# A change to a kernel

A Trainium2 kernel in raw Bass. Each change is traced through the code before it is run; then its result is given, and at the end why.

## The inputs

From the reference program:

~~~python
D_MODEL = 1024
BATCH = 1
SEQ = 512
DEPTH = 4
CTX_LEN = 256
GRID_W = 64
N_MIXERS = 3
EPS = 1e-6
GDN_HEAD_DIM = 128
GDN_QK_HEADS = D_MODEL // GDN_HEAD_DIM
GDN_V_HEADS = 2 * GDN_QK_HEADS
GDN_KEY_DIM = GDN_QK_HEADS * GDN_HEAD_DIM
GDN_VAL_DIM = GDN_V_HEADS * GDN_HEAD_DIM
GDN_CONV_DIM = 2 * GDN_KEY_DIM + GDN_VAL_DIM
GDN_IN_DIM = GDN_CONV_DIM + GDN_VAL_DIM + 4 * GDN_V_HEADS
GDN_CONV_WIDTH = 4
GDN_CHUNK = 64
LRU_WIDTH = D_MODEL
LRU_BLOCKS = 8
LRU_BLOCK = LRU_WIDTH // LRU_BLOCKS
LRU_CONV_WIDTH = 4
LRU_C = 8.0
ATT_HEAD_DIM = 64
ATT_Q_HEADS = D_MODEL // ATT_HEAD_DIM
ATT_KV_HEADS = ATT_Q_HEADS // 4
ATT_GROUP = ATT_Q_HEADS // ATT_KV_HEADS
ATT_Q_DIM = ATT_Q_HEADS * ATT_HEAD_DIM
ATT_KV_DIM = ATT_KV_HEADS * ATT_HEAD_DIM
ATT_IN_DIM = 2 * ATT_Q_DIM + 2 * ATT_KV_DIM
ATT_WINDOW = 128
ATT_BLOCK = 128
ROPE_BASE = 10000.0
N_GDN_LAYERS = (DEPTH + 2) // 3
N_LRU_LAYERS = (DEPTH + 1) // 3
N_ATT_LAYERS = DEPTH // 3
~~~

The reference program's inputs, by name, type and shape:

~~~text
x: float32 [1, 512, 1024]
c: float32 [1, 1024]
ctx: float32 [1, 256, 1024]
c_ctx: float32 [1024]
ada_w: float32 [4, 1024, 3072]
ada_b: float32 [4, 3072]
norm_pre: float32 [4, 1024]
norm_post: float32 [4, 1024]
gdn_w_in: float32 [2, 1024, 6208]
gdn_conv_w: float32 [2, 4, 4096]
gdn_a_log: float32 [2, 2, 16]
gdn_dt_bias: float32 [2, 2, 16]
gdn_g_norm: float32 [2, 128]
gdn_w_out: float32 [2, 2048, 1024]
lru_w_in: float32 [1, 1024, 2048]
lru_conv_w: float32 [1, 4, 1024]
lru_conv_b: float32 [1, 1024]
lru_w_ra: float32 [1, 2, 8, 128, 128]
lru_b_ra: float32 [1, 2, 1024]
lru_w_ri: float32 [1, 2, 8, 128, 128]
lru_b_ri: float32 [1, 2, 1024]
lru_lam: float32 [1, 2, 1024]
lru_w_out: float32 [1, 1024, 1024]
att_w_in: float32 [1, 1024, 2560]
att_sinks: float32 [1, 16]
att_w_out: float32 [1, 1024, 1024]
~~~

## The kernel

This version passes the check below. Parts that the changes do not touch are left out, as marked.

~~~python
from contextlib import ExitStack
import numpy as np
import concourse.bass as bass
from concourse import mybir
F32 = mybir.dt.float32
U32 = mybir.dt.uint32
BF16 = mybir.dt.bfloat16
ACT = mybir.ActivationFunctionType
ALU = mybir.AluOpType
AX = mybir.AxisListType
ds = bass.ds
D = 1024
P = 128
KD = D // P
SEQ, CTX = 512, 256
T = CTX + SEQ
NT = T // P
CT = CTX // P
DEPTH = 4
EPS = 1e-6
# ... lines 21 to 27 left out
LNEXP = "natural_log_exp_and_others"
BIG = 1e30
LAYERS_RUN = DEPTH
def shape_constants():
    r = np.arange(P)
    ident = np.eye(P)
    ones = np.ones((P, P))
# ... lines 35 to 52 left out
    for lv in range(LEVELS):
        blk = r >> lv
        for par in range(2):
            cols = blk[blk % 2 == par]
# ... lines 57 to 60 left out
class Sig:
    def __init__(self, env, name, per=1, step=1, loops=1):
        if name not in env.counted:
            sem = env.ctx.enter_context(env.nc.semaphore(name))
            env.counted[name] = [sem, per * step]
            env.raised.append((sem, per * step))
        entry = env.counted[name]
        self.sem, self.base = entry
        self.per, self.step, self.n = per, step, 0
        entry[1] += loops * per * step
    def at(self, h, k=None):
        k = self.per if k is None else k
        return h * (self.per * self.step) + (self.base + k * self.step)
    def next(self, h):
        self.n = self.n % self.per + 1
        return self.at(h, self.n)
def hold(env, eng):
    eng.sem_inc(env.held, 1)
# ... lines 79 to 83 left out
def build(nc, a):
    ctx = ExitStack()
    with ctx:
        env = Env()
        env.raised = []
        env.nc, env.ctx, env.a, env.counted = nc, ctx, a, {}
        sb = lambda n, s, d=F32: ctx.enter_context(nc.sbuf_tensor(n, s, d))
        env.cst = sb("cst", [P, CST_W])
        env.mask = sb("mask", [P, MASK_W], U32)
        env.vec = sb("vec", [P, 5, P])
        env.mod = sb("mod", [P, DEPTH, 24, 2])
        env.amul = sb("amul", [P, DEPTH, KD, 2])
        env.gmul = sb("gmul", [P, DEPTH, KD, 2])
        env.stat = sb("stat", [P, 8, 16])
        env.epsc = sb("epsc", [P, 4])
        env.identb = sb("identb", [P, P], BF16)
        env.x = sb("x", [P, NT, D])
        env.hT = sb("hT", [P, KD, T])
        env.W = sb("W", [P, 6, KD, P])
        arena_bytes = (nc.sbuf_bytes_remaining() if callable(nc.sbuf_bytes_remaining) else nc.sbuf_bytes_remaining) - 256
        arena_bytes = arena_bytes // 64 * 64
        env.arena_w = arena_bytes // 4
        env.arena = sb("arena", [P, env.arena_w])
        env.ps = ctx.enter_context(nc.psum_tensor("ps", [P, 8, 512], F32))
        env.ident, env.ones, env.upper, env.lower, env.cap_f, env.cap_b, env.perm = (
            env.cst[:, i * P:(i + 1) * P] for i in range(7))
        env.cos, env.sin = (env.cst[:, 7 * P + i * SEQ:7 * P + (i + 1) * SEQ] for i in range(2))
        env.band = env.cst[:, 7 * P + 2 * SEQ:]
        env.m4 = env.mask[:].rearrange("p (two l c) -> p two l c", two=2, l=LEVELS)
        env.held = ctx.enter_context(nc.semaphore("held"))
# ... lines 114 to 121 stand in the diff
            elif l % 3 == 1:
                phases.append(lru_phase(env, l))
# ... lines 124 to 130 stand in the diff
                    eng.sem_inc(sem, first)
            for n, ph in enumerate(phases):
                if kind in ph:
                    ph[kind](eng)
                if n + 1 < len(phases):
# ... lines 136 to 173 left out
def start_phase(env):
    a = env.a
    v = carve(env, ADA_ARENA)
    env.ada_wsem = [Sig(env, f"ada_w{i}", 1, 16, DEPTH) for i in range(ADA_CHUNKS)]
# ... lines 178 to 184 left out
    turned = Sig(env, "vec_turned", 1)
    dve_s = Sig(env, "start_dve", 4)
    act_s = Sig(env, "start_act", 2)
    def sync(sp):
        sp.dma_start(env.cst[:], a["cst"]).then_inc(loaded.sem, 16)
        sp.dma_start(env.mask[:], a["mask"]).then_inc(loaded.sem, 16)
        sp.dma_start(env.x[:, 0:CT, :], a["ctx"].rearrange("o (t p) d -> p (o t) d", p=P)).then_inc(loaded.sem, 16)
        sp.dma_start(env.x[:, CT:NT, :], a["x"].rearrange("o (t p) d -> p (o t) d", p=P)).then_inc(loaded.sem, 16)
        sp.wait_ge(cleared.sem, cleared.at(0))
        for name, blk, row, n in loads:
            src = flat_dram(a[name]).rearrange("(r q) -> r q", q=P)
            for i in range(0, n, P):
                m = min(P, n - i)
                sp.dma_start(v.rows[row:row + m, blk + i // P, :], src[i:i + m, :]).then_inc(loaded.sem, 16)
        for c in range(ADA_CHUNKS):
            ada_load(env, sp, v, env.ada_wsem, slice(0, 1), c)
    def vector(dve):
        dve.memset(v.rows, 0.0).then_inc(cleared.sem, 1)
        dve.wait_ge(turned.sem, turned.at(0))
        dve.tensor_copy(env.vec[:, 0:4, :], env.ps[:, 0, :].rearrange("p (a b) -> p a b", a=4)).then_inc(dve_s.sem, 1)
        dve.wait_ge(dve_s.sem, dve_s.next(0))
        dve.tensor_copy(env.vec[:, 4, :], env.ps[:, 1, 0:P]).then_inc(dve_s.sem, 1)
        dve.wait_ge(dve_s.sem, dve_s.next(0))
        dve.tensor_copy(env.identb[:], env.ident).then_inc(dve_s.sem, 1)
        dve.wait_ge(dve_s.sem, dve_s.next(0))
        dve.memset(env.epsc[:, 0:1], EPS).then_inc(dve_s.sem, 1)
        dve.wait_ge(dve_s.sem, dve_s.next(0))
        dve.memset(env.epsc[:, 1:2], EPS * P)
        dve.memset(env.epsc[:, 2:3], 0.0)
        dve.memset(env.epsc[:, 3:4], 1.0)
# ... lines 215 to 219 left out
    def scalar(act):
        act.wait_ge(dve_s.sem, dve_s.at(0))
        c = env.vec[:, 0, 0:16]
        act.activation(c, c, ACT.Silu).then_inc(act_s.sem, 1)
        act.wait_ge(act_s.sem, act_s.next(0))
        act.copy(env.stat[:, 0, 0:16], c).then_inc(act_s.sem, 1)
    return dict(sync=sync, vector=vector, tensor=tensor, scalar=scalar)
# ... lines 227 to 247 left out
    def sync(sp):
        with sp.Fori(0, DEPTH - 1) as h:
            for c in range(NCH):
                sp.wait_ge(used.sem, used.at(h, c + 1))
                hold(env, sp)
                ada_load(env, sp, v, wsem, ds(h + 1, 1), c)
# ... lines 254 to 273 left out
    def scalar(act):
        with act.Fori(0, DEPTH) as h:
            for c in range(NCH):
                act.wait_ge(used.sem, used.at(h, c + 1))
                act.wait_ge(summed.sem, summed.at(h, c + 1 - 2))
                act.copy(v.part[:, c % 2], env.ps[:, c % 2, :]).then_inc(kept.sem, 1)
                act.wait_ge(kept.sem, kept.next(h))
# ... lines 281 to 288 left out
        bias = env.vec[:, 1, ADAB_ROW:ADAB_ROW + 96].rearrange("p (l n) -> p l n", l=DEPTH)
# ... lines 290 to 305 left out
    return dict(sync=sync, tensor=tensor, scalar=scalar, vector=vector)
def norm_phase(env, l):
# ... lines 308 to 313 left out
    ssq, var, std, rstd = (env.stat[:, i, 0:NT] for i in range(4))
    def scalar(act):
        for t in range(NT):
            act.activation(v.junk[:, t % 2], env.x[:, t], ACT.Square, accum_out=env.stat[:, 0, t:t + 1]).then_inc(sq.sem, 1)
            act.wait_ge(sq.sem, sq.next(0))
        act.wait_ge(dv.sem, dv.at(0, 1))
        act.activation(std, var, ACT.Sqrt).then_inc(sq.sem, 1)
        act.wait_ge(sq.sem, sq.next(0))
        for k in range(KD):
            act.wait_ge(tr.sem, tr.at(0, 2 * k + 2))
            act.activation(env.hT[:, k, CTX:T], env.ps[:, 2 * (k % 2) + 1, :], ACT.Identity,
                           bias=env.mod[:, l, k, 0:1], scale=env.amul[:, l, k, 0:1]).then_inc(ev_l.sem, 1)
            act.wait_ge(ev_l.sem, ev_l.next(0))
    def vector(dve):
        dve.wait_ge(sq.sem, sq.at(0, NT))
        dve.tensor_scalar(var, ssq, 1.0 / D, EPS, ALU.mult, ALU.add).then_inc(dv.sem, 1)
        dve.wait_ge(dv.sem, dv.next(0))
        dve.wait_ge(sq.sem, sq.at(0, NT + 1))
        dve.reciprocal(rstd, std).then_inc(dv.sem, 1)
        dve.wait_ge(dv.sem, dv.next(0))
        for t in range(NT):
            dve.tensor_scalar(v.xn[:, t], env.x[:, t], env.stat[:, 3, t:t + 1], None, ALU.mult).then_inc(dv.sem, 1)
            dve.wait_ge(dv.sem, dv.next(0))
        for k in range(KD):
            dve.wait_ge(tr.sem, tr.at(0, 2 * k + 1))
            dve.tensor_scalar(env.hT[:, k, 0:CTX], env.ps[:, 2 * (k % 2), 0:CTX], env.amul[:, l, k, 1:2],
                              env.mod[:, l, k, 1:2], ALU.mult, ALU.add).then_inc(ev_c.sem, 1)
            dve.wait_ge(ev_c.sem, ev_c.next(0))
# ... lines 342 to 351 left out
    return dict(scalar=scalar, vector=vector, tensor=tensor)
# ... lines 353 to 360 left out
        mm = pe.matmul(env.ps[:, b, 0:t1 - t0], env.ones, src[:, t0:t1], start=True, stop=True)
# ... lines 362 to 372 left out
class Seq:
    def __init__(self, env, name, keys, step=1, inner=None):
        if name not in env.counted:
            sem = env.ctx.enter_context(env.nc.semaphore(name))
            env.counted[name] = [sem, step]
            env.raised.append((sem, step))
        entry = env.counted[name]
        self.name, self.keys = name, list(keys)
        self.sem, self.base, self.step, self.n = entry[0], entry[1], step, 0
        self.place = {key: i for i, key in enumerate(self.keys)}
        self.units = {key[0] for key in self.keys} if inner is None else set(inner)
        entry[1] += step * len(self.keys)
    def at(self, *key):
        if key not in self.place:
            assert key[0] not in self.units, (self.name, key)
            return self.base
        return self.base + self.step * (self.place[key] + 1)
    def up(self, *key):
        assert self.keys[self.n] == key, (self.name, self.keys[self.n], key)
        self.n += 1
        return self.sem, self.step
GU = 2 * GH
# ... lines 395 to 406 stand in the diff
            cost = COST[use[0]] if use[0] in COST else COST[use[1]] if use[0] in "XVZ" else ((1,), (2,))[int(use[1])]
            hi = len(cost) if hi is None else hi
            if lo == 0:
                before[n, use] = (b, last_in.get(b))
                last_in[b] = (n, use)
            first = CT if use == "G0" and short else lo
# ... lines 413 to 425 stand in the diff
                add(use, bank)
                bank = 13 - bank
        spent, goal, at = 0.0, 0.0, 0
# ... lines 429 to 435 stand in the diff
            plan[n, p] = here
            done[n, p] = [use for use, i, k in here if i == k - 1]
            uses += [(n, use) for use in done[n, p]]
        assert at == len(steps)
    return plan, done, uses, before
def gdn_phase(env, l, j):
    a = env.a
    last = l == DEPTH - 1
    LO = CTX if last else 0
    w_in = a["gdn_w_in"][j]
    NEG, KDEC, DCH = range(3)
# ... lines 447 to 453 left out
    QKD = [[v.QKD[2 * u + d] for d in range(2)] for u in range(2)]
    qdw = env.W[:, 3:6].rearrange("p a b c -> p (a b c)").rearrange("p (i c n) -> p i c n", i=4, c=NT)
    QD = [[qdw[:, 2 * u + d] for d in range(2)] for u in range(2)]
    plan, done, uses, before = fill_plan(last)
    U = range(GU)
    SLOTS = range(-2, GU + 1)
    TILES = range(-2, 2 * GH - 2)
    BOTH = range(2)
    seq = lambda name, keys, step=1: Seq(env, "gdn_" + name, keys, step)
    t_w = seq("t_w", [("w",)], 16)
    t_ld = seq("t_ld", [(k,) for k in ("dt0", "dt1", "al0", "al1")], 16)
    t_set = seq("t_set", [(k,) for k in ("sgn", "neg", "zero", "wpad", "r1", "r0f", "r0b", "pad", "xb0", "xb1", "el", "er", "erm0", "erm1", "off", "nid",
                                         "capf", "capb", "hot0", "hot1")])
    t_pad = seq("t_pad", [("w",)])
    t_mm = seq("t_mm", [(k,) for k in ("rows", "turn", "total")])
    t_dve = seq("t_dve", [(k,) for k in ("z0", "z1", "abs", "pos", "sp", "g", "gcf", "gcb", "lnb", "hi", "r1", "mid", "r2", "low", "tok0", "tok1",
                                         "kd0", "kd1", "kt0", "kt1", "neg")])
    t_act = seq("t_act", [(k,) for k in ("al", "e1", "l1", "eg", "neg0", "neg1", "kdec", "dch0", "dch1")])
# ... lines 472 to 476 left out
    eg = seq("eg", [(m, d) for m in U for d in BOTH], 16)
    st = seq("st", [(m,) for m in U], 16)
    ad = Seq(env, "gdn_fill_done", uses, inner=range(GU - 2))
    aev = Seq(env, "gdn_fill_kept", uses, inner=range(GU - 2))
# ... lines 481 to 501 left out
    xrs = seq("x_rs", [(n,) for n in TILES])
# ... lines 503 to 515 left out
    ZC, KC_, QC, VC = 4096, 1024, 0, 2048
# ... lines 517 to 527 left out
    def unit(d, c):
# ... lines 529 to 533 left out
    def cols(c):
        return slice(c * P, (c + 1) * P)
    def padcols(c):
        o = PAD_AT[0] + c * P if c < CT else PAD_AT[1] + (c - CT) * P
        return slice(o, o + P)
    tab = v.table.rearrange("p (k c d) n -> p k c d n", k=3, c=NT)
    R0, R1, R2, R3, R4, R5 = (flat(t) for t in (MF[0], MF[1], MT[0], MT[1], NAT[0], NAT[1]))
    tokT = QKD[0][0]
    parts = [flat(QKD[1][i // 2])[:, 384 * (i % 2):384 * (i % 2) + 384].bitcast(BF16) for i in range(3)]
# ... lines 543 to 548 stand in the diff
        wk = w_in.rearrange("(k p) n -> p k n", p=P)
# ... lines 550 to 573 left out
        sp.wait_ge(t_act.sem, t_act.at("eg"))
# ... lines 575 to 582 left out
        for n in SLOTS:
            m = n + 1
            if 0 <= m < GU:
                sp.wait_ge(ro.sem, ro.at(m - 2, NT - 1, 1))
                sp.wait_ge(qdd.sem, qdd.at(m - 1, 1))
                for d in BOTH:
                    sp.dma_start(flat(QD[m % 2][d]), a["rows"][d, m].partition_broadcast(P)).then_inc(*eg.up(m, d))
            if 0 <= m and m + 1 < GU:
                sp.wait_ge(ad.sem, ad.at(n, "E3"))
                load_el(m + 1)
            if n + 1 in TILES:
                sp.wait_ge(ad.sem, ad.at(n, "X1"))
                load_x(n + 1)
            if n - 1 in U:
# ... lines 597 to 624 stand in the diff
            if starts and prev:
                pe.wait_ge(aev.sem, aev.at(*prev))
            if use[0] == "E":
                d, half = part // 2, part % 2
# ... lines 629 to 728 left out
        def scan(m, p):
            s = p // 3 if p != 1 else 0
            for d in BOTH:
# ... lines 732 to 745 left out
                else:
                    pe.wait_ge(rve.sem, rve.at(m, s, d, "v" if out_at(s) else "k"))
                    if s < NT - 1:
                        if s == 0:
                            pe.wait_ge(aev.sem, aev.at(m // 2 * 2 - 1, "k1"))
# ... lines 751 to 758 left out
                    pe.matmul(ps[:, 4 + d, 3 * P:4 * P], v.V[:, d], QKD[m % 2][d][:, c], start=(s == 0),
# ... lines 760 to 765 stand in the diff
                    scan(n, p)
                for use, i, steps in plan[n, p]:
                    fill(n, use, i, steps)
    def scalar(act):
        ps = env.ps
        hold(env, act)
        act.preload_act_table_set(LNEXP)
        act.wait_ge(t_ld.sem, t_ld.at("al1"))
        act.activation(alc, alc, ACT.Exp).then_inc(*t_act.up("al"))
        act.wait_ge(t_dve.sem, t_dve.at("abs"))
# ... lines 776 to 794 stand in the diff
            three = ps[:, b, 0:384].rearrange("p (c n) -> p c n", n=P)
            padded = slice(PAD_AT[part % 2], PAD_AT[part % 2] + t1 - t0)
            act.wait_ge(ad.sem, ad.at(n, use))
            if use[0] == "E":
                d, half = part // 2, part % 2
                act.wait_ge(ro.sem, ro.at(m - 2, NT - 1, d))
                act.activation(QKD[m % 2][d][:, 3 * half:3 * half + 3], three, ACT.Exp).then_inc(*aev.up(n, use))
            elif use[0] == "X":
                act.wait_ge(convx.sem, convx.at(n - 1, 3))
                act.copy(v.pad[:, 0, padded], src).then_inc(*aev.up(n, use))
            elif use[0] == "V":
                act.wait_ge(convv.sem, convv.at(m - 1, 3))
                act.wait_ge(ad.sem, ad.at(n - 1, "t1"))
# ... lines 808 to 850 left out
        def values(m, s):
            for d in BOTH:
                c = chunk(d, s)
                act.wait_ge(rv.sem, rv.at(m, s, d))
                if s < NT - 1:
                    act.activation(v.VK[:, d], ps[:, 4 + d, P:2 * P], ACT.Copy,
                                   scale=sc_col(KDEC, c, m, d)).then_inc(*rve.up(m, s, d, "k"))
                if out_at(s):
                    act.copy(v.V[:, d], ps[:, 4 + d, P:2 * P]).then_inc(*rve.up(m, s, d, "v"))
        def silu_x(n):
            h = (n + 2) // 2
            act.wait_ge(convx.sem, convx.at(n, 3))
            act.wait_ge(ad.sem, ad.at(n - 1, "G1"))
            if n % 2 == 0:
                act.wait_ge(ad.sem, ad.at(n - 1, "k1"))
# ... lines 866 to 868 left out
            for i, (t0, t1) in enumerate(PARTS):
# ... lines 870 to 873 left out
        def silu_v(m):
            act.wait_ge(convv.sem, convv.at(m, 3))
            for i, (t0, t1) in enumerate(PARTS):
                act.activation(v.pad[:, 1, PAD_AT[i]:PAD_AT[i] + t1 - t0], v.acc[:, 1, t0 + 2 * i:t1 + 2 * i],
# ... lines 878 to 886 stand in the diff
                    values(n, p // 3)
                if p == 9 and n in TILES:
                    silu_x(n)
                if p == 11:
                    hold(env, act)
                    act.preload_act_table_set(LNEXP)
# ... lines 893 to 896 left out
    def vector(dve):
        ps = env.ps
        dve.memset(sgn, 1.0).then_inc(*t_set.up("sgn"))
# ... lines 900 to 924 left out
        dve.tensor_copy(hot[:, 1], env.ident[:, 0:1].broadcast_to([P, P])).then_inc(*t_set.up("hot1"))
# ... lines 926 to 935 left out
        dve.tensor_tensor(R0, R0, R1, ALU.add).then_inc(*t_dve.up("sp"))
        dve.wait_ge(t_dve.sem, t_dve.at("sp"))
# ... lines 938 to 943 left out
        dve.tensor_copy(R2[64:P], R0[64:P]).then_inc(*t_dve.up("lnb"))
        dve.wait_ge(t_dve.sem, t_dve.at("lnb"))
# ... lines 946 to 954 left out
        dve.wait_ge(t_mm.sem, t_mm.at("turn"))
        dve.tensor_copy(tokT[:, 0:4], ps[:, 2, :].rearrange("p (c n) -> p c n", n=P)).then_inc(*t_dve.up("tok0"))
        dve.tensor_copy(tokT[:, 4:6], ps[:, 3, 0:2 * P].rearrange("p (c n) -> p c n", n=P)).then_inc(*t_dve.up("tok1"))
        dve.wait_ge(t_dve.sem, t_dve.at("tok1"))
# ... lines 959 to 961 left out
        dve.wait_ge(t_mm.sem, t_mm.at("total"))
# ... lines 963 to 966 left out
        dve.wait_ge(t_act.sem, t_act.at("dch1"))
        dve.tensor_scalar(tab[:, NEG], tab[:, NEG], -1.0, None, ALU.mult).then_inc(*t_dve.up("neg"))
        dve.wait_ge(t_dve.sem, t_dve.at("neg"))
# ... lines 970 to 979 left out
        def levels(m, p):
# ... lines 981 to 983 left out
                    dve.wait_ge(aev.sem, aev.at(m - 1, ("E1", "E3")[d]))
                    dve.tensor_tensor(NAT[d], v.KK, QKD[m % 2][d], ALU.mult).then_inc(*natd.up(m, d))
            elif p < 15:
                lv = (p - 2) // 2
                s = 1 << lv
                for d in BOTH:
                    wide = lambda t: t.rearrange("p (b s) -> p b s", s=s).unsqueeze(1).broadcast_to([P, NT, 64 // s, s])
                    bank = lambda b: ps[:, b, 0:384].rearrange("p (c b s) -> p c b s", c=NT, s=s)
# ... lines 992 to 1016 left out
                    dve.wait_ge(aev.sem, aev.at(m - 1 if m % 2 == 0 else m - 2, "G1"))
                    c = LO // P
                    dve.tensor_tensor(QKD[m % 2][d][:, c:NT], QKD[m % 2][d][:, c:NT], v.QK[:, c:NT], ALU.mult).then_inc(*qkd.up(m, d))
        def scan(m, p):
            s = p // 3
            for d in BOTH:
# ... lines 1023 to 1027 left out
                else:
# ... lines 1029 to 1037 left out
                    if s == LO // P and d == 0:
                        dve.wait_ge(st.sem, st.at(m - 2))
# ... lines 1040 to 1043 left out
        def finish(m):
            ot = v.OT[:, m % 2, LO:T]
            dve.wait_ge(ors.sem, ors.at(m))
# ... lines 1047 to 1053 stand in the diff
            for p in range(POS):
                if p == 0 and n % 2 and m in U:
                    dve.wait_ge(aev.sem, aev.at(n - 1, "G1"))
# ... lines 1057 to 1061 left out
                if p == 7 and n in TILES:
                    h = (n + 2) // 2
                    dve.wait_ge(aev.sem, aev.at(n, "X1"))
                    dve.wait_ge(sx.sem, sx.at(n - 1, 1))
                    conv(0, h + (8 if n % 2 == 0 else 0), convx, n, q_from(n))
# ... lines 1067 to 1073 stand in the diff
                    t = v.k if n % 2 == 0 else v.q
                    dve.wait_ge(xrs.sem, xrs.at(n))
                    lo = q_from(n)
                    dve.tensor_tensor(t[:, lo:T], t[:, lo:T], v.sq[:, lo:T], ALU.mult).then_inc(*nrm.up(n))
    def gpsimd(pool):
        pool.wait_ge(t_set.sem, t_set.at("hot1"))
        pool.wait_ge(t_dve.sem, t_dve.at("neg"))
        idb = env.ident.unsqueeze(1).broadcast_to([P, NT, P])
# ... lines 1082 to 1115 left out
    return dict(sync=sync, tensor=tensor, scalar=scalar, vector=vector, gpsimd=gpsimd)
def lru_phase(env, l):
# ... lines 1118 to 1122 left out
    seq = lambda name, keys, step=1: Seq(env, "lru_" + name, keys, step)
    per = lambda *inner: [(n,) + k for n in N for k in inner]
# ... lines 1125 to 1130 left out
    st = seq("st", per(*one), 16)
# ... lines 1132 to 1150 left out
    def sync(sp):
        w_in = a["lru_w_in"][j].rearrange("(k p) n -> p k n", p=P)
        gw = (a["lru_w_ra"][j], a["lru_w_ri"][j])
        def load_u(n):
            sp.dma_start(env.W[:, n % 2], w_in[:, :, U0 + n * P:U0 + (n + 1) * P]).then_inc(*wu.up(n))
        def load_z(n):
            sp.dma_start(env.W[:, 2 + n % 2], w_in[:, :, n * P:(n + 1) * P]).then_inc(*wz.up(n))
        def load_g(n):
            for g in range(4):
                sp.dma_start(v.gw[n % 2][:, g], gw[g % 2][g // 2, n]).then_inc(*wg.up(n, g))
        load_u(0)
        load_z(0)
        load_g(0)
        for n in N:
            if n + 1 < LRU_N:
                sp.wait_ge(ud.sem, ud.at(n))
                load_u(n + 1)
                sp.wait_ge(zd.sem, zd.at(n))
                load_z(n + 1)
                sp.wait_ge(gd.sem, gd.at(n, 3))
                load_g(n + 1)
            if n >= 1:
                sp.wait_ge(og.sem, og.at(n - 1, 1))
                sp.wait_ge(st.sem, st.at(n - 2))
                sp.dma_start(a["scratch"][n - 1], v.gt[(n - 1) % 2]).then_inc(*st.up(n - 1))
        sp.wait_ge(og.sem, og.at(LRU_N - 1, 1))
        sp.wait_ge(st.sem, st.at(LRU_N - 2))
        sp.dma_start(a["scratch"][LRU_N - 1], v.gt[(LRU_N - 1) % 2]).then_inc(*st.up(LRU_N - 1))
        sp.wait_ge(st.sem, st.at(LRU_N - 1))
    def tensor(pe):
        ps = env.ps
# ... lines 1182 to 1204 left out
        ps = env.ps
# ... lines 1206 to 1313 left out
    def gpsimd(pool):
        for n in N:
            for d in range(2):
                pool.wait_ge(sig.sem, sig.at(n, 2 * d + 1, 1))
                for i, (t0, t1) in enumerate(PARTS):
                    x = v.i[n % 2][:, d, t0:t1]
                    pool.tensor_tensor(x, x, u_part(n, i), ALU.mult).then_inc(*iu.up(n, d, i))
    return dict(sync=sync, tensor=tensor, scalar=scalar, vector=vector, gpsimd=gpsimd)
# ... lines 1322 to 1328 left out
        steps = [(use, i, c) for use in ATT_USES for i, c in enumerate(ATT_COST.get(use, ATT_COST.get(use[-1])))]
        last = {use: max(i for u, i, c in steps if u == use) for use in ATT_USES}
        each = sum(c for _, _, c in steps) / ATT_STEP
        spent, goal, at = 0.0, 0.0, 0
# ... lines 1333 to 1345 left out
def att_phase(env, l):
# ... lines 1347 to 1354 left out
    seq = lambda name, keys, step=1: Seq(env, "att_" + name, keys, step)
# ... lines 1356 to 1360 left out
    before = {}
    for g in G:
        for i, use in enumerate(ATT_USES):
# ... lines 1364 to 1377 left out
    st = seq("st", [(g,) for g in G], 16)
    ad = seq("fill_done", [(g, use) for g in G for use in ATT_USES])
    aev = seq("fill_act", [(g, use) for g in G for use in ATT_USES if use not in on_dve])
# ... lines 1381 to 1396 left out
    QC, KC, VC, ZC = 0, 1024, 1280, 1536
# ... lines 1398 to 1444 left out
        ps = env.ps
# ... lines 1446 to 1529 left out
    def scalar(act):
        ps = env.ps
# ... lines 1532 to 1549 left out
        def exps(p):
# ... lines 1551 to 1553 left out
            for i in range(2):
# ... lines 1555 to 1559 left out
                act.activation(v.s[n % 2][:, r, 0:w], pair_cols(w, i), ACT.Exp, bias=v.nm[:, n % 2, r:r + 1],
                               accum_out=v.sums[:, n % 2, r:r + 1]).then_inc(*ex.up(p, i))
# ... lines 1562 to 1580 left out
        ps = env.ps
# ... lines 1582 to 1643 left out
    def gpsimd(pool):
        for g in G:
            k = v.k[g % 2][:, CTX:T]
            pool.wait_ge(dev.sem, dev.at(g, "kp"))
            pool.tensor_tensor(k, k, v.rot, ALU.add).then_inc(*rad.up(g, "k"))
            for u in range(2):
                q = v.q[g % 2][:, u, CTX:T]
                pool.wait_ge(ad.sem, ad.at(g, f"qp{u}"))
                pool.tensor_tensor(q, q, env.cos, ALU.mult).then_inc(*cosd.up(g, u))
                pool.wait_ge(dev.sem, dev.at(g, f"qp{u}"))
# ... lines 1654 to 1659 stand in the diff
    KC = 16 if name == "gdn" else 8
# ... lines 1661 to 1762 stand in the diff
def kernel(**inputs):
# ... lines 1764 to 1768 left out
    for name in _INS:
        arrays[f"in_{name}"] = np.ascontiguousarray(inputs[name])
        aps[name] = nc.dram_tensor(f"in_{name}", arrays[f"in_{name}"].shape, F32, kind="ExternalInput").ap()
    for name, arr, dt in (("cst", cst, F32), ("mask", mask, U32)):
        arrays[f"in_{name}"] = arr
        aps[name] = nc.dram_tensor(f"in_{name}", arr.shape, dt, kind="ExternalInput").ap()
    aps["rows"] = nc.dram_tensor("decay_rows", (2, 16, T), F32).ap()
    aps["split"] = nc.dram_tensor("decay_split", (2, 16, 6, T), BF16).ap()
    aps["scratch"] = nc.dram_tensor("gated", (16, P, T), F32).ap()
    aps["out"] = nc.dram_tensor("out_0", (1, SEQ, D), F32, kind="ExternalOutput").ap()
    build(nc, aps)
    return _run(nc, [arrays], core_ids=[0]).results[0]["out_0"]
~~~

## The check

Each version is built for the chip and then run in the instruction-level simulator with its race detector on. The run must end, and the outputs must be finite and agree with the reference within bounds. A version can fail by a data race, a semaphore race, a deadlock, NaN or inf, wrong values, a read of memory that it has not written, or a refusal by the build. The simulator fills memory that was never written with NaN and refuses most reads of bytes that still belong to an earlier tile.

## Change 1, to the kernel above

~~~diff
--- before.py
+++ after.py
@@ -114,8 +114,8 @@
         env.bar = ctx.enter_context(nc.semaphore("phase_done"))
         phases = [start_phase(env), ada_phase(env)]
         gdn_i = 0
+        phases.append(norm_phase(env, 0))
         for l in range(LAYERS_RUN):
-            phases.append(norm_phase(env, l))
             if l % 3 == 0:
                 phases.append(gdn_phase(env, l, gdn_i))
                 gdn_i += 1
@@ -124,7 +124,6 @@
             else:
                 phases.append(att_phase(env, l))
             phases.append(out_phase(env, l))
-        phases.append(store_phase(env))
         def run(kind, eng):
             if kind == "gpsimd":
                 for sem, first in env.raised:
@@ -395,12 +394,14 @@
 POS = 20
 FILL = (8, 7, 3, 6, 4, 4, 5, 6, 2, 6, 4, 4, 5, 6, 2, 2, 6, 4, 2, 99)
 AFTER = {"x": 12, "G": 16, "k": 16, "t": 16}
+FIRST = {"X0": 0, "X1": 1, "V0": 2, "V1": 4, "Z0": 6, "Z1": 8, "x0": 12, "x1": 12, "G0": 16, "G1": 16}
 SPLIT = {2: (0, 6, 8), 4: (0, 3, 5, 7, 8), 6: (0, 2, 4, 5, 6, 7, 8)}
 COST = {"E": (0.5, 0.15, 0.15, 0.15), "0": (1,) * 8, "1": (2,) * 8, "G": (0.52,) * 3, "t": (0.26,) * 3, "k": (0.26,) * 3}
 def fill_plan(last):
     plan, done, uses, before, last_in = {}, {}, [], {}, {}
     for n in range(-2, GU + 1):
         unit, tile = 0 <= n + 1 < GU, n < 2 * GH - 2
+        fresh = unit and n >= 0
         short = last and n % 2 == 1
         steps, bank = [], 6
         def add(use, b, lo=0, hi=None):
@@ -413,13 +414,15 @@
             steps.extend((use, i, len(cost), cost[i]) for i in range(first, hi))
         order = [f"E{i}" for i in range(4)] * unit + (["X1"] if short else ["X0", "X1"]) * tile
         order += (["o1"] if last else ["o0", "o1"]) * (0 <= n - 1 < GU)
-        order += ["V0", "V1"] * unit + (["x1"] if short else ["x0", "x1"]) * tile + ["Z0"] * (unit and not last)
+        order += ["V0", "V1"] * fresh + (["x1"] if short else ["x0", "x1"]) * tile + ["Z0"] * (fresh and not last)
+        if n == -2:
+            order = ["X0", "X1", "V0", "V1"] + ["Z0"] * (not last) + ["Z1", "x0", "x1"]
         for use in order:
             add(use, bank)
             bank = 13 - bank
         small = ["G0", "G1"] * tile + ["k0", "k1"] * (tile and n % 2) + ["t0", "t1"] * unit
         for i, use in enumerate(small):
-            if unit:
+            if fresh:
                 add("Z1", bank, *SPLIT[len(small)][i:i + 2])
                 add(use, 13 - bank)
             else:
@@ -429,7 +432,8 @@
         for p in range(POS):
             goal += FILL[p]
             here = []
-            while at < len(steps) and spent < goal and p >= AFTER.get(steps[at][0][0], 0):
+            least = (lambda use: FIRST[use]) if n == -2 else (lambda use: AFTER.get(use[0], 0))
+            while at < len(steps) and (spent < goal or n == -2) and p >= least(steps[at][0]):
                 here.append(steps[at][:3])
                 spent += steps[at][3]
                 at += 1
@@ -543,6 +547,8 @@
     hot = QKD[0][1]
     sgn, dtc, alc = (env.stat[:, 6, i:i + 1] for i in range(3))
     wraw, wpad = env.W[:, 3, :, 0:64], env.W[:, 4]
+    def vz(n):
+        return -2 if n == -1 else n
     def q_from(n):
         return CTX if last and n % 2 else 0
     def sync(sp):
@@ -597,28 +603,32 @@
                 sp.wait_ge(og.sem, og.at(n - 1, 1))
                 sp.dma_start(a["scratch"][n - 1][:, LO:T], v.OT[:, (n - 1) % 2, LO:T]).then_inc(*st.up(n - 1))
             if 0 <= m and m + 1 < GU:
-                sp.wait_ge(ad.sem, ad.at(n, "V1"))
+                sp.wait_ge(ad.sem, ad.at(vz(n), "V1"))
                 load_v(m + 1)
-                sp.wait_ge(ad.sem, ad.at(n, "Z1"))
+                sp.wait_ge(ad.sem, ad.at(vz(n), "Z1"))
                 load_z(m + 1)
         sp.wait_ge(st.sem, st.at(GU - 1))
     def tensor(pe):
         ps = env.ps
         pe.wait_ge(t_pad.sem, t_pad.at("w"))
         project(pe, env, 4, (0, 1)).then_inc(*t_mm.up("rows"))
-        pe.wait_ge(t_dve.sem, t_dve.at("lnb"))
-        for c in range(NT):
-            mm = pe.transpose(ps[:, 2 + c // 4, cols(c % 4)], R2[:, cols(c)], env.ident)
-        mm.then_inc(*t_mm.up("turn"))
-        pe.wait_ge(t_dve.sem, t_dve.at("tok1"))
-        pe.wait_ge(t_set.sem, t_set.at("hot1"))
-        for d in BOTH:
-            mm = pe.matmul(ps[:, 4 + d, 0:NT * 16], hot[:, d], tokT[:, :, 32 * d:32 * d + 16], start=True, stop=True)
-        mm.then_inc(*t_mm.up("total"))
-        pe.wait_ge(t_act.sem, t_act.at("dch1"))
-        pe.wait_ge(t_dve.sem, t_dve.at("neg"))
+        def table(p):
+            if p == 3:
+                pe.wait_ge(t_dve.sem, t_dve.at("lnb"))
+                for c in range(NT):
+                    mm = pe.transpose(ps[:, 2 + c // 4, cols(c % 4)], R2[:, cols(c)], env.ident)
+                mm.then_inc(*t_mm.up("turn"))
+            if p == 5:
+                pe.wait_ge(t_dve.sem, t_dve.at("tok1"))
+                pe.wait_ge(t_set.sem, t_set.at("hot1"))
+                for d in BOTH:
+                    mm = pe.matmul(ps[:, 4 + d, 0:NT * 16], hot[:, d], tokT[:, :, 32 * d:32 * d + 16], start=True, stop=True)
+                mm.then_inc(*t_mm.up("total"))
+            if p == POS - 1:
+                pe.wait_ge(t_act.sem, t_act.at("dch1"))
+                pe.wait_ge(t_dve.sem, t_dve.at("neg"))
         def fill(n, use, i, steps):
-            m, part = n + 1, int(use[1])
+            m, part = max(n + 1, 0), int(use[1])
             b, prev = before[n, use]
             t0, t1 = PARTS[part % 2]
             starts = i == 0 or (use == "G0" and q_from(n) and i == CT)
@@ -760,6 +770,8 @@
                               stop=True).then_inc(*ro.up(m, s, d))
         for n in SLOTS:
             for p in range(POS):
+                if n == -2:
+                    table(p)
                 if n + 1 in U and p >= 2:
                     levels(n + 1, p)
                 if n in U and 1 <= p <= 17:
@@ -776,19 +788,23 @@
         act.activation(R1, R1, ACT.Exp, scale=-1.0).then_inc(*t_act.up("e1"))
         act.wait_ge(t_act.sem, t_act.at("e1"))
         act.activation(R1, R1, ACT.Ln, bias=env.epsc[:, 3:4]).then_inc(*t_act.up("l1"))
-        act.wait_ge(t_dve.sem, t_dve.at("gcb"))
-        act.activation(R5[0:64], R2[0:64], ACT.Exp).then_inc(*t_act.up("eg"))
-        act.wait_ge(t_dve.sem, t_dve.at("tok1"))
-        for d in BOTH:
-            act.activation(tab[:, NEG, :, d], tokT[:, :, 32 * d:32 * d + 16], ACT.Exp).then_inc(*t_act.up(f"neg{d}"))
-        act.wait_ge(t_dve.sem, t_dve.at("kt1"))
-        act.activation(tab[:, KDEC], tab[:, KDEC], ACT.Exp).then_inc(*t_act.up("kdec"))
-        for d in BOTH:
-            act.activation(tab[:, DCH, :, d], ps[:, 4 + d, 0:NT * 16].rearrange("p (c n) -> p c n", n=16),
-                           ACT.Exp).then_inc(*t_act.up(f"dch{d}"))
-        act.wait_ge(t_act.sem, t_act.at("dch1"))
+        def table(p):
+            if p == 2:
+                act.wait_ge(t_dve.sem, t_dve.at("gcb"))
+                act.activation(R5[0:64], R2[0:64], ACT.Exp).then_inc(*t_act.up("eg"))
+            if p == 4:
+                act.wait_ge(t_dve.sem, t_dve.at("tok1"))
+                for d in BOTH:
+                    act.activation(tab[:, NEG, :, d], tokT[:, :, 32 * d:32 * d + 16], ACT.Exp).then_inc(*t_act.up(f"neg{d}"))
+            if p == 6:
+                act.wait_ge(t_dve.sem, t_dve.at("kt1"))
+                act.activation(tab[:, KDEC], tab[:, KDEC], ACT.Exp).then_inc(*t_act.up("kdec"))
+                for d in BOTH:
+                    act.activation(tab[:, DCH, :, d], ps[:, 4 + d, 0:NT * 16].rearrange("p (c n) -> p c n", n=16),
+                                   ACT.Exp).then_inc(*t_act.up(f"dch{d}"))
+                act.wait_ge(t_act.sem, t_act.at("dch1"))
         def keep(n, use):
-            m, part = n + 1, int(use[1])
+            m, part = max(n + 1, 0), int(use[1])
             b = before[n, use][0]
             t0, t1 = PARTS[part % 2]
             src = ps[:, b, 0:t1 - t0]
@@ -878,9 +894,12 @@
                                ACT.Silu).then_inc(*sv.up(m, i))
         for n in SLOTS:
             m = n + 1
-            hold(env, act)
-            act.preload_act_table_set(LNEXP)
+            if n > -2:
+                hold(env, act)
+                act.preload_act_table_set(LNEXP)
             for p in range(POS):
+                if n == -2:
+                    table(p)
                 if m in U and p >= 1:
                     levels(m, p)
                 if n in U and p % 3 == 1 and p <= 16:
@@ -1047,7 +1066,7 @@
             dve.scalar_tensor_tensor(ot, ot, env.vec[:, 1, GN_ROW + j:GN_ROW + j + 1], v.sq[:, LO:T],
                                      ALU.mult, ALU.mult).then_inc(*og.up(m, 0))
             dve.wait_ge(og.sem, og.at(m, 0))
-            dve.wait_ge(aev.sem, aev.at(m - 1, "Z1"))
+            dve.wait_ge(aev.sem, aev.at(vz(m - 1), "Z1"))
             dve.tensor_tensor(ot, ot, v.sz[:, m % 2, LO:T], ALU.mult).then_inc(*og.up(m, 1))
         for n in SLOTS:
             m = n + 1
@@ -1067,7 +1086,7 @@
                 if p == 9 and n - 1 in U:
                     finish(n - 1)
                 if p == 13 and m in U:
-                    dve.wait_ge(aev.sem, aev.at(n, "V1"))
+                    dve.wait_ge(aev.sem, aev.at(vz(n), "V1"))
                     dve.wait_ge(sv.sem, sv.at(m - 1, 1))
                     conv(1, 16 + m, convv, m, 0)
                 if p == 15 and n in TILES:
@@ -1654,6 +1673,9 @@
                 pool.wait_ge(cosd.sem, cosd.at(g, u))
                 pool.tensor_tensor(q, q, v.rot, ALU.add).then_inc(*rad.up(g, u))
     return dict(sync=sync, tensor=tensor, scalar=scalar, vector=vector, gpsimd=gpsimd)
+OUT_AHEAD = 2
+OUT_TURN = {(2, 3): 0, (3, 1): 1, (3, 3): 2, (4, 2): 3, (5, 2): 4}
+OUT_ORDER = ("Y0", "Y1", "X0", "X1", "E0", "Y2", "E1", "X2", "E2", "Y3", "X3", "E3", "Y4", "X4", "E4", "Y5", "X5", "E5")
 def out_phase(env, l):
     a = env.a
     name = ("gdn", "lru", "att", "gdn")[l]
@@ -1661,102 +1683,163 @@
     w_out = a[name + "_w_out"][l // 3].rearrange("(k p) n -> p k n", p=P)
     last = l == DEPTH - 1
     tiles = list(range(CT, NT)) + ([] if last else list(range(CT)))
+    TN = range(len(tiles))
+    order = [(s[0], int(s[1])) for s in OUT_ORDER if int(s[1]) < len(tiles) and not (last and s[0] != "Y")]
+    turn = {} if last else OUT_TURN
     v = carve(env, [("g", (KC, T)), ("w", (KC, D))])
     wf = env.W[:].rearrange("p a b c -> p (a b c)")
     gb = wf[:, 0:2 * D].rearrange("p (s n) -> p s n", s=2)
-    dg = wf[:, 2 * D:2 * D + 2 * 512].rearrange("p (i n) -> p i n", i=2)
-    yt = wf[:, 4 * D:6 * D].rearrange("p (i n) -> p i n", i=2)
-    NGRP = KC // 4
-    ld = [Sig(env, f"out_ld{i}", 8, 16) for i in range(NGRP)]
-    dgd = Sig(env, "out_dgd", 16)
-    gbm = Sig(env, "out_gbm", 4)
-    gbe = Sig(env, "out_gbe", 4)
-    mmd = Sig(env, "out_mm", len(tiles))
-    sqd = Sig(env, f"out_sq{len(tiles)}", 3 * len(tiles))
-    std = Sig(env, f"out_st{len(tiles)}", 5 * len(tiles))
-    xad = Sig(env, f"out_xa{len(tiles)}", len(tiles))
+    dg = wf[:, 2 * D:3 * D].rearrange("p (i n) -> p i n", i=2)
+    yt, junk, xn = (wf[:, i * D:(i + 1) * D] for i in (3, 4, 5))
+    seq = lambda name, keys, step=1: Seq(env, "out_" + name, keys, step)
+    per = lambda m: [(n, i) for n in TN for i in range(m)]
+    ld = [seq(f"ld{k}", [("g",), ("w",)], 16) for k in range(KC)]
+    dgd = seq("diag", [(n, i) for n in range(4) for i in range(4)])
+    gbm = seq("gain_mm", [(n,) for n in range(4)])
+    gbe = seq("gain", [(n,) for n in range(4)])
+    mmd = seq("mm", per(2))
+    ysq = seq("y_square", per(2))
+    yvar = seq("y_var", per(2))
+    ystd = seq("y_std", per(1))
+    yrs = seq("y_rstd", per(1))
+    ym = seq("y_scaled", per(2))
+    xad = seq("x_added", per(1))
+    xsq = seq("x_square", per(0 if last else 1))
+    xvar = seq("x_var", per(0 if last else 1))
+    xstd = seq("x_std", per(0 if last else 1))
+    xrs = seq("x_rstd", per(0 if last else 1))
+    xnd = seq("x_norm", per(0 if last else 1))
+    trd = seq("turned", per(0 if last else 1))
+    hta = seq("h_act", per(0 if last else 4))
+    htd = seq("h_dve", per(0 if last else 4))
+    stored = seq("stored", per(1) if last else [], 16)
     def sync(sp):
+        g0 = CTX if last else 0
         for k in range(KC):
-            g0 = CTX if last else 0
-            sp.dma_start(v.g[:, k, g0:T], a["scratch"][k][:, g0:T]).then_inc(ld[k // 4].sem, 16)
-            sp.dma_start(v.w[:, k], w_out[:, k]).then_inc(ld[k // 4].sem, 16)
-    def bank(t):
-        return 2 * ((t - CT) if t >= CT else t)
+            sp.dma_start(v.g[:, k, g0:T], a["scratch"][k][:, g0:T]).then_inc(*ld[k].up("g"))
+            sp.dma_start(v.w[:, k], w_out[:, k]).then_inc(*ld[k].up("w"))
+        if last:
+            for n, t in enumerate(tiles):
+                sp.wait_ge(xad.sem, xad.at(n, 0))
+                sp.dma_start(a["out"][0, (t - CT) * P:(t - CT + 1) * P], env.x[:, t]).then_inc(*stored.up(n, 0))
+            sp.wait_ge(stored.sem, stored.at(len(tiles) - 1, 0))
+    def bank(n):
+        return 2 * (n % 4)
+    def side(n):
+        return 0 if tiles[n] >= CT else 1
     def tensor(pe):
         ps = env.ps
+        def product(n, i, k):
+            t = tiles[n]
+            return pe.matmul(ps[:, bank(n) + i, :], v.g[:, k, t * P:(t + 1) * P], v.w[:, k, i * 512:(i + 1) * 512],
+                             start=(k == 0), stop=(k == KC - 1))
+        def gain(n):
+            pe.wait_ge(dgd.sem, dgd.at(n, 3))
+            pe.matmul(ps[:, 4 + n, :], env.ones, dg[:, n % 2], start=True, stop=True).then_inc(*gbm.up(n))
+        def turned(n):
+            pe.wait_ge(xnd.sem, xnd.at(n, 0))
+            for k in range(KD):
+                mm = pe.transpose(ps[:, bank(n) + k // 4, (k % 4) * P:(k % 4 + 1) * P], xn[:, k * P:(k + 1) * P], env.ident)
+            mm.then_inc(*trd.up(n, 0))
+        for k in range(KC):
+            pe.wait_ge(ld[k].sem, ld[k].at("w"))
+            for n in range(OUT_AHEAD):
+                for i in range(2):
+                    mm = product(n, i, k)
+                    if k == KC - 1:
+                        mm.then_inc(*mmd.up(n, i))
+            if k < 4:
+                gain(k)
+        for n in TN[OUT_AHEAD:]:
+            if n < 4:
+                pe.wait_ge(gbe.sem, gbe.at(bank(n) - 4 + 1))
+            else:
+                pe.wait_ge(hta.sem, hta.at(n - 4, 3))
+                pe.wait_ge(htd.sem, htd.at(n - 4, 3))
+            for q in range(4):
+                i = q // 2
+                for k in range(q % 2 * KC // 2, (q % 2 + 1) * KC // 2):
+                    mm = product(n, i, k)
+                if q % 2:
+                    mm.then_inc(*mmd.up(n, i))
+                if (n, q) in turn:
+                    turned(turn[n, q])
+        if not last:
+            turned(len(tiles) - 1)
+    def scalar(act):
+        ps = env.ps
         for n in range(4):
-            pe.wait_ge(dgd.sem, dgd.at(0, 4 * n + 4))
-            pe.matmul(ps[:, n, :], env.ones, dg[:, n % 2], start=True, stop=True).then_inc(gbm.sem, 1)
-        pe.wait_ge(gbe.sem, gbe.at(0))
-        for k in range(KC):
-            if k % 4 == 0:
-                pe.wait_ge(ld[k // 4].sem, ld[k // 4].at(0))
-            for t in range(CT, NT):
+            act.wait_ge(gbm.sem, gbm.at(n))
+            act.copy(gb[:, n // 2, (n % 2) * 512:(n % 2 + 1) * 512], ps[:, 4 + n, :]).then_inc(*gbe.up(n))
+        drawn = [ysq.base, xsq.base]
+        for stage, n in order:
+            t, s = tiles[n], side(n)
+            if stage == "Y":
+                act.wait_ge(xsq.sem, drawn[1])
                 for i in range(2):
-                    mm = pe.matmul(ps[:, bank(t) + i, :], v.g[:, k, t * P:(t + 1) * P], v.w[:, k, i * 512:(i + 1) * 512],
-                                   start=(k == 0), stop=(k == KC - 1))
-                if k == KC - 1:
-                    mm.then_inc(mmd.sem, 1)
-        if not last:
-            for t in range(CT):
-                pe.wait_ge(std.sem, std.at(0, 5 * (t + 1)))
-                for i in range(2):
-                    for k in range(KC):
-                        mm = pe.matmul(ps[:, bank(t) + i, :], v.g[:, k, t * P:(t + 1) * P], v.w[:, k, i * 512:(i + 1) * 512],
-                                       start=(k == 0), stop=(k == KC - 1))
-                mm.then_inc(mmd.sem, 1)
-    def scalar(act):
+                    act.wait_ge(mmd.sem, mmd.at(n, i))
+                    act.wait_ge(ysq.sem, ysq.at(n - 1, i))
+                    act.activation(junk[:, i * 512:(i + 1) * 512], ps[:, bank(n) + i, :], ACT.Square,
+                                   accum_out=env.stat[:, 4, 2 * n + i:2 * n + i + 1]).then_inc(*ysq.up(n, i))
+                drawn[0] = ysq.at(n, 1)
+                act.wait_ge(yvar.sem, yvar.at(n, 1))
+                act.activation(env.stat[:, 6, n:n + 1], env.stat[:, 5, n:n + 1], ACT.Sqrt).then_inc(*ystd.up(n, 0))
+            elif stage == "X":
+                act.wait_ge(xad.sem, xad.at(n, 0))
+                act.wait_ge(ysq.sem, drawn[0])
+                act.wait_ge(xsq.sem, xsq.at(n - 1, 0))
+                act.activation(junk, env.x[:, t], ACT.Square, accum_out=env.stat[:, 0, n:n + 1]).then_inc(*xsq.up(n, 0))
+                drawn[1] = xsq.at(n, 0)
+                act.wait_ge(xvar.sem, xvar.at(n, 0))
+                act.activation(env.stat[:, 2, n:n + 1], env.stat[:, 1, n:n + 1], ACT.Sqrt).then_inc(*xstd.up(n, 0))
+            else:
+                act.wait_ge(trd.sem, trd.at(n, 0))
+                for k in range(4, KD):
+                    act.activation(env.hT[:, k, t * P:(t + 1) * P], ps[:, bank(n) + 1, (k - 4) * P:(k - 3) * P], ACT.Identity,
+                                   bias=env.mod[:, l + 1, k, s:s + 1],
+                                   scale=env.amul[:, l + 1, k, s:s + 1]).then_inc(*hta.up(n, k - 4))
+    def vector(dve):
+        ps = env.ps
         for n in range(4):
-            act.wait_ge(gbm.sem, gbm.at(0, n + 1))
-            act.copy(gb[:, n // 2, (n % 2) * 512:(n % 2 + 1) * 512], env.ps[:, n, :]).then_inc(gbe.sem, 1)
-            act.wait_ge(gbe.sem, gbe.next(0))
-        for n, t in enumerate(tiles):
-            act.wait_ge(mmd.sem, mmd.at(0, n + 1))
-            act.wait_ge(xad.sem, xad.at(0, n - 1))
-            for i in range(2):
-                act.activation(yt[:, n % 2, i * 512:(i + 1) * 512], env.ps[:, bank(t) + i, :], ACT.Square,
-                               accum_out=env.stat[:, 4, 2 * n + i:2 * n + i + 1]).then_inc(sqd.sem, 1)
-                act.wait_ge(sqd.sem, sqd.next(0))
-            act.wait_ge(std.sem, std.at(0, 5 * n + 2))
-            act.activation(env.stat[:, 6, n:n + 1], env.stat[:, 5, n:n + 1], ACT.Sqrt).then_inc(sqd.sem, 1)
-            act.wait_ge(sqd.sem, sqd.next(0))
-    def vector(dve):
-        for n in range(4):
-            s = n // 2
-            dve.wait_ge(gbm.sem, gbm.at(0, n - 1))
+            dve.wait_ge(gbm.sem, gbm.at(n - 2))
             for i in range(4):
                 k = (n % 2) * 4 + i
-                dve.tensor_scalar(dg[:, n % 2, i * P:(i + 1) * P], env.ident, env.gmul[:, l, k, s:s + 1], None,
-                                  ALU.mult).then_inc(dgd.sem, 1)
-                dve.wait_ge(dgd.sem, dgd.next(0))
-        dve.wait_ge(gbe.sem, gbe.at(0))
-        for n, t in enumerate(tiles):
+                dve.tensor_scalar(dg[:, n % 2, i * P:(i + 1) * P], env.ident, env.gmul[:, l, k, n // 2:n // 2 + 1], None,
+                                  ALU.mult).then_inc(*dgd.up(n, i))
+        dve.wait_ge(gbe.sem, gbe.at(3))
+        for stage, n in order:
+            t, s = tiles[n], side(n)
             st = lambda r: env.stat[:, r, n:n + 1]
-            dve.wait_ge(sqd.sem, sqd.at(0, 3 * n + 2))
-            dve.tensor_tensor(st(5), env.stat[:, 4, 2 * n:2 * n + 1], env.stat[:, 4, 2 * n + 1:2 * n + 2], ALU.add).then_inc(std.sem, 1)
-            dve.wait_ge(std.sem, std.next(0))
-            dve.tensor_scalar(st(5), st(5), 1.0 / D, EPS, ALU.mult, ALU.add).then_inc(std.sem, 1)
-            dve.wait_ge(std.sem, std.next(0))
-            dve.wait_ge(sqd.sem, sqd.at(0, 3 * n + 3))
-            dve.reciprocal(st(7), st(6)).then_inc(std.sem, 1)
-            dve.wait_ge(std.sem, std.next(0))
-            for i in range(2):
-                c = slice(i * 512, (i + 1) * 512)
-                dve.scalar_tensor_tensor(yt[:, n % 2, c], env.ps[:, bank(t) + i, :], st(7),
-                                         gb[:, 0 if t >= CT else 1, c], ALU.mult, ALU.mult).then_inc(std.sem, 1)
-                dve.wait_ge(std.sem, std.next(0))
-    def gpsimd(pool):
-        for n, t in enumerate(tiles):
-            pool.wait_ge(std.sem, std.at(0, 5 * n + 5))
-            pool.tensor_tensor(env.x[:, t], env.x[:, t], yt[:, n % 2], ALU.add).then_inc(xad.sem, 1)
-            pool.wait_ge(xad.sem, xad.next(0))
-    return dict(sync=sync, tensor=tensor, scalar=scalar, vector=vector, gpsimd=gpsimd)
-def store_phase(env):
-    out_s = Sig(env, "stored", 1, 16)
-    def sync(sp):
-        sp.dma_start(env.a["out"].rearrange("o (t p) d -> p (o t) d", p=P), env.x[:, CT:NT, :]).then_inc(out_s.sem, 16)
-        sp.wait_ge(out_s.sem, out_s.at(0))
-    return dict(sync=sync)
+            if stage == "Y":
+                dve.wait_ge(ysq.sem, ysq.at(n, 1))
+                dve.tensor_tensor(st(5), env.stat[:, 4, 2 * n:2 * n + 1], env.stat[:, 4, 2 * n + 1:2 * n + 2],
+                                  ALU.add).then_inc(*yvar.up(n, 0))
+                dve.wait_ge(yvar.sem, yvar.at(n, 0))
+                dve.tensor_scalar(st(5), st(5), 1.0 / D, EPS, ALU.mult, ALU.add).then_inc(*yvar.up(n, 1))
+                dve.wait_ge(ystd.sem, ystd.at(n, 0))
+                dve.reciprocal(st(7), st(6)).then_inc(*yrs.up(n, 0))
+                dve.wait_ge(yrs.sem, yrs.at(n, 0))
+                dve.wait_ge(xad.sem, xad.at(n - 1, 0))
+                for i in range(2):
+                    c = slice(i * 512, (i + 1) * 512)
+                    dve.scalar_tensor_tensor(yt[:, c], ps[:, bank(n) + i, :], st(7), gb[:, s, c],
+                                             ALU.mult, ALU.mult).then_inc(*ym.up(n, i))
+                dve.wait_ge(ym.sem, ym.at(n, 1))
+                dve.tensor_tensor(env.x[:, t], env.x[:, t], yt, ALU.add).then_inc(*xad.up(n, 0))
+            elif stage == "X":
+                dve.wait_ge(xsq.sem, xsq.at(n, 0))
+                dve.tensor_scalar(st(1), st(0), 1.0 / D, EPS, ALU.mult, ALU.add).then_inc(*xvar.up(n, 0))
+                dve.wait_ge(xstd.sem, xstd.at(n, 0))
+                dve.reciprocal(st(3), st(2)).then_inc(*xrs.up(n, 0))
+                dve.wait_ge(xrs.sem, xrs.at(n, 0))
+                dve.wait_ge(trd.sem, trd.at(n - 1, 0))
+                dve.tensor_scalar(xn, env.x[:, t], st(3), None, ALU.mult).then_inc(*xnd.up(n, 0))
+            else:
+                dve.wait_ge(trd.sem, trd.at(n, 0))
+                for k in range(4):
+                    dve.tensor_scalar(env.hT[:, k, t * P:(t + 1) * P], ps[:, bank(n), k * P:(k + 1) * P], env.amul[:, l + 1, k, s:s + 1],
+                                      env.mod[:, l + 1, k, s:s + 1], ALU.mult, ALU.add).then_inc(*htd.up(n, k))
+    return dict(sync=sync, tensor=tensor, scalar=scalar, vector=vector)
 _INS = ["x", "c", "ctx", "c_ctx", "ada_w", "ada_b", "norm_pre", "norm_post", "gdn_w_in", "gdn_conv_w", "gdn_a_log",
         "gdn_dt_bias", "gdn_g_norm", "gdn_w_out", "lru_w_in", "lru_conv_w", "lru_conv_b", "lru_w_ra", "lru_b_ra",
         "lru_w_ri", "lru_b_ri", "lru_lam", "lru_w_out", "att_w_in", "att_sinks", "att_w_out"]
~~~

### Trace

1. The hunks in order:
 - build: `norm_phase` is appended once, for layer 0, and `store_phase` goes.
 - fill plan: `FIRST`, `fresh` and a special order for slot -2; banks 6 and 7.
 - gdn sync: `vz` maps slot -1 to -2 for V1 and Z1.
 - gdn tensor: the table work moves to p = 3, 5, 19 of slot -2; banks 2 to 5; fill's `m` is clamped to 0.
 - gdn scalar: the table work moves to p = 2, 4, 6, keep's `m` is clamped, and one preload is skipped.
 - gdn vector: two waits use `vz`.
 - out_phase: rewritten with `Seq` counters. It now makes next layer's `hT` and stores `out`; gpsimd leaves it.

2. Plan for n = -2. Order is X0 X1 V0 V1 Z0 Z1 x0 x1, then G0 G1, on banks 6,7,6,7,... `unit` is false, so no E or t. At p=0 X0 is taken, p=1 X1, p=2 V0, p=4 V1, p=6 Z0, p=8 Z1, p=12 x0 and x1, p=16 G0 and G1. The goal is waived by `or n == -2`, so `at == len(steps)` holds. At n=-1 `fresh` is false, so V and Z of unit 0 are not issued twice. In the last layer Z0 is absent, as before. From n=0 on the order of the steps does not change.

3. Do readers still wait for the moved V and Z? `Seq.at` returns `base` for a missing key outside `units`, so `aev.at(-1, "V1")` would be a silent non-wait. Printed readers are load_v/load_z (`vz(n)`), conv at p=13 (`vz(n)`) and finish (`vz(m - 1)`, m=0 gives -2). All name slot -2. V's `convv.at(m - 1, 3)` with m=0 and `ad.at(n - 1, "t1")` with n=-2 give base, correct for a first use. Closed for these.

4. Clamp side effect: for X, x and G in slot -2, `m` is now 0 instead of -1. The printed X branch uses only n. The G and x branches of fill and keep are left out; a wait there on this unit's own later event would behave differently. That cannot be settled here.

5. Can the interleaved table deadlock?
 - PE: rows; p0 X0, p1 X1, p2 V0 (bank 6, after X0 is kept), p3 waits `lnb`, p5 waits `tok1`.
 - ACT: al, e1, l1 before the loop; p2 waits `gcb`, p4 `tok1`, p6 `kt1`.
 - DVE: gcb and lnb need l1 and rows; tok0 needs turn (PE p3); the total wait needs PE p5; `neg` needs dch1 (ACT p6).
 - PE p4 V1 needs the keep of X1 (ACT p1); PE p6 Z0 needs the keep of V0, at ACT p2, before its p4 wait. PE p8 Z1 needs V1, kept at ACT p4 after tok1, which PE p3 has already enabled.
 Each wait points to something earlier. PE p19 waits dch1 and neg, both free of later PE work. No cycle.

6. Do early fills touch table storage? Fills write banks 6 and 7; rows uses 0,1, the transposes 2,3, the totals 4,5. Scratch R0 to R5 is MF, MT, NAT; tokT, hot and parts are QKD. Printed slot -2 keeps write `v.pad`. DVE's memset under `t_set` "pad" could meet ACT's copy of X0 into `v.pad[:, 0]`: ACT has waited `t_dve.at("abs")`, incremented after hot1 in DVE program order. The waits among lines 900 to 935 are left out. The order is plausible, with a small remainder. Destinations of Z and G keeps are also left out, though `finish` reads `v.sz` and `levels` reads `v.KK`.

7. Does slot -1 still start after the table? PE waits dch1 and neg at p=19 before `levels(0, 2)` and before E0. ACT's E keep, overwriting tokT, waits for E0's `ad`, hence neg. Pool keeps its own neg wait. Banks 4,5 are reused after dch1, banks 2,3 after tok1. Closed.

8. Out counters. Per `ld[k]`, two DMAs add 32 and PE waits for "w" = base+32, the full sum, so the order of the two does not matter. `stored` waits on its full sum of 64. Empty key lists in the last layer return base, already reached. `raised` gives each new semaphore its first step. Roughly 20 semaphores are added; the total cannot be formed.

9. Out banks, six tiles: bank(n) = 0,2,4,6,0,2. Gains take 4 to 7 while tiles 0,1 accumulate in 0 to 3. n=2 (4,5) waits gbe(1); n=3 (6,7) waits gbe(3). n=4 waits E0 (`hta`, `htd`), n=5 waits E1. `turned(n)` rewrites bank(n) after xnd(n). DVE reached that after its own ym(n,1) wait and after ysq(n,1), so both readers are finished. turned(3) at (4,2) lands in 6,7 while bank 1 accumulates; turned(4) at (5,2) lands in 0,1 while 2,3 work. In E, ACT reads bank+1 and DVE reads bank. In Y, DVE reads after ysq(n,1). No collision.

10. Out progress. turned(0) at (2,3) needs Y0 Y1 X0: ready. turned(1) at (3,1) needs X1, which needs trd(0). turned(2) at (3,3) needs E0, Y2, E1, X2; trd(1) and mmd(2) are earlier. turned(3) at (4,2) needs Y3, E2, X3, with mmd(3) and trd(2) done. turned(4) needs mmd(4) and E3. turned(5) comes last, after mmd(5). ACT and DVE share `order`, and ACT's yvar and xad waits are met inside the same or an earlier stage. No deadlock.

11. Out SBUF. `wf` has 6144 = 6·1024 columns: gb 0:2048, dg 2048:3072, yt, junk, xn at 3, 4, 5. junk: Y waits xsq `drawn[1]` and ysq(n-1,i); X waits ysq `drawn[0]` and xsq(n-1). xn waits trd(n-1), yt waits xad(n-1), dg waits gbm(n-2). DVE's read of x for xn follows xsq(n), which ACT issued after xad(n). stat row 4 reaches column 11 of 16.

12. Values. `amul` and `mod` use l+1 with side 0 for latents and 1 for ctx, as norm_phase did; `gb` has the same sides. hT k 0..3 come from DVE and 4..7 from ACT. The last layer runs only Y0..Y3 and stores x tiles after xad. The closing writes of hT have no trailing wait, but start_phase's last memsets had none either and line 136 onward, the phase barrier, is left out; those memsets feed `epsc` later.

13. No printed line gives a fault. Riskiest is V and Z of unit 0 moving a slot early, where a missed key waits for nothing; `vz` closes the printed readers. The remaining risk sits in the left-out G, x and Z branches with the clamped `m`. The forecast is a pass.

Verdict before the run: it passes the check (chance of passing: 77 in 100).

### Result

The version passed the check. It also gave the right result on a Trainium2 chip.

## Why change 1 passed

A near version deadlocked:

~~~text
DeadlockException: Deadlock detected!
simulate(): machine quiescent with 5 timeline(s) still parked — deadlock:
  The program has branches, so an instruction said to be still to come may never run.
  Core 0: SP is stuck at I-38295 (UnconditionalBranch, just after kernel.py:1724): out_stored (Sem208) is 80 and must be >= 368. Everything found on this core that adds to it has run; SP I-1055 (DMACopy, kernel.py:1724) is the last in program order.
  Core 0: PE is stuck at I-38303 (EventSemaphore, just after kernel.py:1734): barrier_Pool_Activation_PE_DVE_SP_release (Sem97) is 0 and must be >= 1. PL I-38310 (EventSemaphore) would add 4, but comes 1 instruction after I-38309, where PL is stuck.
[cut]
~~~

From that version to this one:

~~~diff
--- before.py
+++ after.py
@@ -1705,13 +1705,13 @@
     ym = seq("y_scaled", per(2))
     xad = seq("x_added", per(1))
-    xsq = seq("x_square", per(1))
-    xvar = seq("x_var", per(1))
-    xstd = seq("x_std", per(1))
-    xrs = seq("x_rstd", per(1))
-    xnd = seq("x_norm", per(1))
-    trd = seq("turned", per(1))
-    hta = seq("h_act", per(4))
-    htd = seq("h_dve", per(4))
-    stored = seq("stored", per(1), 16)
+    xsq = seq("x_square", per(0 if last else 1))
+    xvar = seq("x_var", per(0 if last else 1))
+    xstd = seq("x_std", per(0 if last else 1))
+    xrs = seq("x_rstd", per(0 if last else 1))
+    xnd = seq("x_norm", per(0 if last else 1))
+    trd = seq("turned", per(0 if last else 1))
+    hta = seq("h_act", per(0 if last else 4))
+    htd = seq("h_dve", per(0 if last else 4))
+    stored = seq("stored", per(1) if last else [], 16)
     def sync(sp):
         g0 = CTX if last else 0
~~~

The easiest place to break is the count behind `stored`. In `Seq`, `entry[1] += step * len(self.keys)` moves the base for the next phase whether or not any instruction raises the semaphore. Only the `if last:` branch of `sync` issues the DMAs that carry `stored.up(n, 0)`. The declaration must therefore be empty in the other layers, and `stored = seq("stored", per(1) if last else [], 16)` makes it so. The base starts at 16 and stays there through three layers; the last layer adds 4 × 16, and `stored.at(3, 0)` is 80.

The near version declared `per(1)` in every layer. Six tiles in each of three layers add 3 × 96 = 288 to the base without one DMA. The last base is 304 and the wait asks for 304 + 64 = 368, while the semaphore ends at 16 + 64 = 80. The message prints both: "is 80 and must be >= 368". PE, stuck at a barrier release, is likely only a follower.

The `per(0 if last ...)` lines keep the same agreement. Their surplus fell in the last layer, after which no out phase follows, so they are likely not what stopped the run. The rule that decides is in the code: every declared key must be raised once where a later phase takes its base from the same counter.

The trace in hindsight. The forecast was right. Step 8 is nearest to the cause: it finds that `stored` waits for its full sum and that empty lists return the base. It does not ask what layers 0 to 2 do to that base, and never forms the wait value of 80. Steps 9 to 11 close the bank, progress and buffer risks of the new out phase, and their numbers recount correctly.

Steps 4, 6 and 12 rested on left-out lines: the G, x and Z branches with the clamped `m`, the pad memsets, and the phase barrier. The result settles these doubts for the checker and, as to the right result, for the chip run made.

To carry over. When a phase that repeats per layer declares semaphore keys but raises them only under a condition, check that the declared list is empty exactly where nothing is raised, and compute the last layer's wait value from the running base.
